# Two-layer trunk: gated feed-forwards around a three-branch token mixer, then RMS norm

A Trainium2 kernel in Tile, and a series of changes to it. Each change is traced through the code, then its result is given.

`trunk_kernel` keeps the activations in `xs` and walks a list of phases, feed-forward or mixer, for two layers. Weight units arrive by `nc.sync` DMAs into `raw` tiles and are split into `hi` and `lo` parts, and `form_a` or `form_b` forms each product from three matmuls that accumulate in banks of tag `mm`. Side work such as `x_half`, `branch_c` and `branch_b` is written as generators, which `E.tick` steps between matmuls, so the pacing constants set the code order. Tiles come from pools with a fixed number of slots per tag, and the framework derives semaphores and slot waits from the recorded accesses to each tile. After the last phase the kernel computes `rms`, scales `xs` by it and by `fnorm`, and stores four pieces of `out`.

## The inputs

The reference program's inputs, by name, type and shape:

~~~text
x: float32 [1, 256, 1024]
ffn1_norm: float32 [2, 1024]
ffn1_w_in: float32 [2, 1024, 4096]
ffn1_w_out: float32 [2, 2048, 1024]
mix_norm: float32 [2, 1024]
w_in: float32 [2, 1024, 7636]
b_gate: float32 [2, 3072]
b_forget: float32 [2, 8]
conv_w: float32 [2, 4, 1536]
a_log: float32 [2, 4]
dt_bias: float32 [2, 4]
delta_norm: float32 [2, 128]
w_branch_a: float32 [2, 512, 1024]
w_branch_b: float32 [2, 512, 1024]
w_branch_c: float32 [2, 512, 1024]
w_out: float32 [2, 1024, 1024]
ffn2_norm: float32 [2, 1024]
ffn2_w_in: float32 [2, 1024, 4096]
ffn2_w_out: float32 [2, 2048, 1024]
final_norm: float32 [1024]
~~~

## The kernel

This version passes the check below. Parts that the changes do not touch are left out, as marked.

~~~python
from contextlib import ExitStack
import numpy as np
import concourse.bass as bass
import concourse.tile as tile
from concourse import mybir
from concourse._compat import with_exitstack
F32 = mybir.dt.float32
F32R = mybir.dt.float32r
AF = mybir.ActivationFunctionType
OP = mybir.AluOpType
AX = mybir.AxisListType
P = 128
D = 1024
T = 256
KD = D // P
DEPTH = 2
FFN = 2 * D
BW = D // 2
CD = 128
EPS = 1e-6
L2_EPS = 1e-6
NEG = -1e30
GONE = -3e38
TOPK = T // 4
UK = 2
UN = 512
SCOLS = 468
S_IQ, S_IK, S_AK, S_AV, S_IW, S_BF, S_CB, S_CA = 0, 256, 320, 384, 448, 452, 460, 464
LEVELS = (16,)
C_ID, C_TRI, C_MASK, C_MASKT, C_LVL = 0, 128, 384, 640, 768
C_ROPE = C_LVL + 128 * len(LEVELS)
C_SEL = C_ROPE + 32
C_D16 = C_SEL + 10
C_O16 = C_D16 + 128
C_E16 = C_O16 + 128
N_CONST = C_E16 + 16
P_NORM, P_CONV = 0, 24
N_PAR = 72
R_DN, R_ALOG, R_DT, R_BF = 0, 128, 132, 136
N_ROW = 144
LOG1P = [1.0 / (2 * i + 1) for i in range(9)]
CP = 0.6
CADD = 1
SEQ = (("g", 0), ("g", 1), ("b", 0), ("g", 2), ("b", 1), ("b", 2))
PACE = 0.6
OFF = 1000
EOFF = 1000
GD = 3.0
LIM = 3.0
class Engine:
    def __init__(self, emit, engine, fixed, per):
        self.emit, self.engine, self.fixed, self.per, self.t = emit, engine, fixed, per, 0.0
    def __getattr__(self, name):
        f = getattr(self.engine, name)
        def call(*args, **kw):
            aps = [a for a in (*args, *kw.values()) if hasattr(a, "shape")]
            n = max(int(np.prod(a.shape[1:])) for a in aps)
            per = self.per
            if kw.get("op") == OP.pow:
                per = 0.17
            e = self.emit
            cost = self.fixed + per * n
            self.t = max(self.t, e.t) + cost
            e.chain = max(self.t, e.chain + cost + (0.0 if e.last is self else 0.15))
            e.last = self
            e.fin = max(e.fin, e.chain)
            return f(*args, **kw)
        return call
class Emit:
    def __init__(self, tc, raw_pool, hl_pool, units, n_raw, n_hl):
# ... lines 71 to 73 left out
        self.units, self.n_raw, self.n_hl = units, n_raw, n_hl
        self.t = self.fin = self.chain = 0.0
        self.last = None
        self.limit = LIM
# ... lines 78 to 83 left out
    def issue_dma(self):
        i = self.dma_i
        if i < len(self.units):
            ap, n = self.units[i]
            r = self.raw_pool.tile([P, UK, UN], F32, name=f"raw{i}", tag="raw")
            self.nc.sync.dma_start(r[:, :, :n], ap)
            self.raw[i] = r
            self.dma_i += 1
    def split(self):
# ... lines 93 to 97 left out
        hi = self.hl_pool.tile([P, UK, UN], F32R, name=f"hi{i}", tag="hi")
        lo = self.hl_pool.tile([P, UK, UN], F32R, name=f"lo{i}", tag="lo")
# ... lines 100 to 105 left out
    def next_unit(self):
        while self.split_i < min(self.used + self.n_hl, len(self.units)):
            self.split()
        self.used += 1
        return self.parts.pop(self.used - 1)
    def mm(self, out, lhsT, rhs, start=True, stop=True, cost=0.218):
        self.nc.tensor.matmul(out, lhsT, rhs, start=start, stop=stop, skip_group_check=True)
        self.t += cost
    def tr(self, out, in_, ident):
        self.nc.tensor.transpose(out, in_, ident)
        self.t += 0.11
    def add(self, gen, rank=0, pace=PACE):
        task = [self.t, gen, self.t, rank, pace]
        self.tasks.append(task)
        self.tasks.sort(key=lambda a: a[3])
        return task
    def run(self, gen):
        task = self.add(gen)
        self.step(task)
        return task
    def step(self, task):
        self.fin, self.chain, self.last = self.t, self.t, None
        try:
            d = next(task[1]) or 0.0
            task[2] = max(task[2], self.fin + 0.25) + d
            task[0] = self.t + task[4] * max(task[2] - self.t, 0.0)
        except StopIteration:
            self.tasks = [a for a in self.tasks if a is not task]
    def live(self, task):
        return any(a is task for a in self.tasks)
    def tick(self):
        for task in list(self.tasks):
            if max(self.V.t, self.S.t) > self.t + self.limit:
                return
            if task[0] <= self.t and self.live(task):
                self.step(task)
    def finish(self, task):
        while self.live(task):
            self.step(task)
    def finish_all(self):
        while self.tasks:
            self.step(min(self.tasks, key=lambda a: a[0]))
@with_exitstack
def trunk_kernel(ctx: ExitStack, tc: tile.TileContext, x, consts, par, rows, bgate, fnorm,
                 wf1i, wf1o, wf2i, wf2o, wmx, wms, wbr, wmo, out, phases=None, dbg=None):
    nc = tc.nc
    if phases is None:
        phases = [(p, l) for l in range(DEPTH) for p in ("f1", "m", "f2")]
    cp = ctx.enter_context(tc.tile_pool(name="cp", bufs=1))
    rawp = ctx.enter_context(tc.tile_pool(name="rawp", bufs=4))
    hlp = ctx.enter_context(tc.tile_pool(name="hlp", bufs=3))
    wk = ctx.enter_context(tc.tile_pool(name="wk", bufs=2))
    dp = ctx.enter_context(tc.tile_pool(name="dp", bufs=2, space=bass.MemoryType.DRAM))
    ps = ctx.enter_context(tc.tile_pool(name="ps", bufs=4, space=bass.MemoryType.PSUM))
    pa = ctx.enter_context(tc.tile_pool(name="pa", bufs=2, space=bass.MemoryType.PSUM))
    pc = ctx.enter_context(tc.tile_pool(name="pc", bufs=2, space=bass.MemoryType.PSUM))
    units = []
    for p, l in phases:
        if p == "m":
            for c in (0, 1, 2, "s", 3, 7, 4, 5, 6, *SEQ):
                if c == "s":
                    units += [(wms[l, u], SCOLS) for u in range(4)]
                elif isinstance(c, tuple) and c[0] == "g":
                    units += [(wmx[l, 8 + 2 * c[1] + n, u], UN) for n in range(2) for u in range(4)]
                elif isinstance(c, tuple):
                    units += [(wbr[l, c[1], n, u], UN) for n in range(2) for u in range(2)]
                else:
                    units += [(wmx[l, c, u], UN) for u in range(4)]
            units += [(wmo[l, n, u], UN) for h in range(2) for n in range(2) for u in (2 * h, 2 * h + 1)]
        else:
            wi, wo = (wf1i, wf1o) if p == "f1" else (wf2i, wf2o)
            units += [(wi[l, c, u], UN) for c in range(8) for u in range(4)]
            units += [(wo[l, c, u], UN) for c in range(2) for u in range(8)]
    E = Emit(tc, rawp, hlp, units, 4, 3)
    V, S, G = E.V, E.S, E.G
    xs = cp.tile([P, 2, D], F32, name="xs")
    for tb in range(2):
        nc.sync.dma_start(xs[:, tb, :], x[tb])
    cst = cp.tile([P, N_CONST], F32, name="cst")
    nc.scalar.dma_start(cst, consts)
    prm = cp.tile([P, DEPTH, N_PAR], F32, name="prm")
    nc.scalar.dma_start(prm, par)
    for _ in range(4):
        E.issue_dma()
    row = cp.tile([P, DEPTH, N_ROW], F32, name="row")
    nc.scalar.dma_start(row, bass.AP(tensor=rows.tensor, offset=rows.offset,
                                     ap=[[0, P], [N_ROW, DEPTH], [1, N_ROW]]))
    ident = cst[:, C_ID:C_ID + P]
    tri1 = cst[:, C_TRI:C_TRI + 2 * P]
    ones = cst[:, C_TRI + P:C_TRI + 2 * P]
    mask = cst[:, C_MASK:C_MASK + 2 * P]
    maskT = cst[:, C_MASKT:C_MASKT + P]
    mhalf = cp.tile([P, 8], F32, name="mhalf")
    V.memset(mhalf, -0.5)
    phalf = cp.tile([P, 8], F32, name="phalf")
    V.memset(phalf, 0.5)
    has_m = any(p == "m" for p, _ in phases)
    if has_m:
        ohr = cp.tile([P, 8], F32R, name="ohr")
        V.tensor_copy(ohr, cst[:, C_SEL + 2:C_SEL + 10])
    def k4(name, dt=F32):
        return wk.tile([P, 1024], dt, name=name, tag="k4", bufs=21)
    def ktiles(name, n):
        return [v3(k4(name, F32R), 4) for _ in range(n)]
    def kt(s, k, n=1):
        return s[k // 4][:, k % 4, :] if n == 1 else s[k // 4][:, k % 4:k % 4 + n, :]
    def kt32(s, k, n=1):
        a = s[k // 4].bitcast(F32)
        return a[:, k % 4, :] if n == 1 else a[:, k % 4:k % 4 + n, :]
    def v3(t, a):
        return t.rearrange("p (a b) -> p a b", a=a)
    def sumsq(ssq, n):
        for tb in range(2):
            sq = wk.tile([P, 512], F32, name="sq", tag="k2", bufs=6)
            S.activation(sq, xs[:, tb, n * 512:(n + 1) * 512], AF.Square,
                                 accum_out=ssq[:, tb, n:n + 1])
    def rms(ssq):
        r = wk.tile([P, 2], F32, name="rstd", tag="rstd", bufs=2)
        V.tensor_tensor(r, ssq[:, :, 0], ssq[:, :, 1], op=OP.add)
        V.tensor_scalar(r, r, 1.0 / D, EPS, op0=OP.mult, op1=OP.add)
        G.tensor_tensor(out=r, in0=r, in1=mhalf[:, :2], op=OP.pow)
        return r
    def x_half(nrm, n, xh, xl, ssq):
        sumsq(ssq, n)
        yield
        for j in range(2):
            pt = (pa if j else pc).tile([P, 2, T], F32, name="xt", tag="s")
            for i in range(2):
                k = 4 * n + 2 * j + i
                for tb in range(2):
                    E.tr(pt[:, i, tb * P:(tb + 1) * P], xs[:, tb, k * P:(k + 1) * P], ident)
            for i in range(2):
                k = 4 * n + 2 * j + i
                gain = nrm[:, k:k + 1]
                S.activation(kt(xh, k), pt[:, i, :], AF.Identity, scale=gain)
                V.scalar_tensor_tensor(kt(xl, k), pt[:, i, :], gain, kt32(xh, k),
                                               op0=OP.mult, op1=OP.subtract)
    def new_xt():
        xh, xl = ktiles("xh", 2), ktiles("xl", 2)
        ssq = wk.tile([P, 2, 2], F32, name="ssq", tag="ssq", bufs=2)
        return xh, xl, ssq
    def form_a(pt, sh, sl, ks, wh, wl, n, first, last):
        for tb in range(2):
            t0 = tb * P
            for i in range(UK):
                k = ks + i
                a, b = first and i == 0, last and i == UK - 1
                E.mm(pt[tb][:, :n], kt(sh, k)[:, t0:t0 + P], wh[:, i, :n], a, False, 0.216)
                E.mm(pt[tb][:, :n], kt(sh, k)[:, t0:t0 + P], wl[:, i, :n], False, False, 0.216)
                E.mm(pt[tb][:, :n], kt(sl, k)[:, t0:t0 + P], wh[:, i, :n], False, b, 0.216)
                E.tick()
    def form_b(pt, sh, sl, ks, wh, wl, first, last):
        for m in range(4):
            o = pt[m // 2][:, (m % 2) * T:(m % 2 + 1) * T]
            m0 = m * P
            for i in range(UK):
                k = ks + i
                a, b = first and i == 0 and m % 2 == 0, last and i == UK - 1
                E.mm(o, wh[:, i, m0:m0 + P], kt(sh, k), a, False, 0.109)
                E.mm(o, wh[:, i, m0:m0 + P], kt(sl, k), False, False, 0.109)
                E.mm(o, wl[:, i, m0:m0 + P], kt(sh, k), False, b, 0.109)
            E.tick()
    def banks(name):
        return [ps.tile([P, 512], F32, name=name, tag="mm") for _ in range(2)]
    def gemm(sh, sl, form, n=UN, need=()):
        pt = banks("pt")
        for u in range(KD // UK):
            wh, wl = E.next_unit()
            for uu, task in need:
                if uu == u:
                    E.finish(task)
            if form == "a":
                form_a(pt, sh, sl, u * UK, wh, wl, n, u == 0, u == KD // UK - 1)
            else:
                form_b(pt, sh, sl, u * UK, wh, wl, u == 0, u == KD // UK - 1)
        return pt
    def ffn_act(pt, c, rs, hh, hl):
        h = []
        for tb in range(2):
            th = wk.tile([P, T], F32, name="th", tag="k1", bufs=5)
            S.activation(th, pt[tb][:, :T], AF.Tanh, scale=rs[:, 2 + tb:3 + tb])
            a = wk.tile([P, T], F32, name="ha", tag="k1", bufs=5)
            V.scalar_tensor_tensor(a, th, 1.0, pt[tb][:, :T], op0=OP.add, op1=OP.mult)
            b = wk.tile([P, T], F32, name="hb", tag="k1", bufs=5)
            V.scalar_tensor_tensor(b, pt[tb][:, T:], rs[:, 4 + tb:5 + tb], a, op0=OP.mult, op1=OP.mult)
            h.append(b)
        yield
        tp = (pa if c % 2 else pc).tile([P, 2, T], F32, name="hT", tag="s")
        for i in range(2):
            for tb in range(2):
                E.tr(tp[:, i, tb * P:(tb + 1) * P], h[tb][:, i * P:(i + 1) * P], ident)
        S.activation(kt(hh, 2 * c, 2), tp, AF.Copy)
        V.tensor_tensor(kt(hl, 2 * c, 2), tp, kt32(hh, 2 * c, 2), op=OP.subtract)
    def norm_gain(i, l):
        return prm[:, l, P_NORM + 8 * i:P_NORM + 8 * (i + 1)]
    def next_norm(pi):
        if pi + 1 < len(phases):
            p, l = phases[pi + 1]
            return norm_gain({"f1": 0, "m": 1, "f2": 2}[p], l)
        return None
    def ffn(pi, st):
        xh, xl, ssq, tasks = st
        hh, hl = ktiles("hh", 4), ktiles("hl", 4)
        nxt = next_norm(pi)
        htask = []
        rs = None
        for c in range(8):
            need = [(0, tasks[0]), (2, tasks[1])] if c == 0 else ()
            pt = gemm(xh, xl, "a", need=need)
            if c == 0:
                r = rms(ssq)
                rs = wk.tile([P, 6], F32, name="rs", tag="rs")
                V.tensor_scalar(rs[:, 2:4], r, 0.5, None, op0=OP.mult)
                V.tensor_tensor(rs[:, 4:6], rs[:, 2:4], r, op=OP.mult)
            htask.append(E.run(ffn_act(pt, c, rs, hh, hl)))
        new = new_xt()
        ntasks = []
        for n in range(2):
            pt = banks("po")
            for u in range(8):
                wh, wl = E.next_unit()
                E.finish(htask[u])
                form_a(pt, hh, hl, u * UK, wh, wl, UN, u == 0, u == 7)
            for tb in range(2):
                xn = xs[:, tb, n * 512:(n + 1) * 512]
                V.scalar_tensor_tensor(xn, pt[tb], 0.5, xn, op0=OP.mult, op1=OP.add)
            if nxt is not None:
                ntasks.append(E.run(x_half(nxt, n, new[0], new[1], new[2])))
            else:
                sumsq(new[2], n)
        return (*new, ntasks)
    def k2(name):
        return wk.tile([P, 512], F32, name=name, tag="k2", bufs=6)
    def tiny(name, n, bufs=2):
        return wk.tile([P, n], F32, name=name, tag="t_" + name, bufs=bufs)
    def rows_bc(r, name):
        pt = pa.tile([P, 512], F32, name="bc", tag="s")
        for tb in range(2):
            E.tr(pt[:, tb * P:(tb + 1) * P], r[:, tb:tb + 1].to_broadcast([P, P]), ident)
        o = wk.tile([P, T], F32, name=name, tag=name, bufs=1)
        S.activation(o, pt[:, :T], AF.Copy)
        return o
    def conv_evac(pt, xpad, rbc):
        for j in range(2):
            V.tensor_tensor(xpad[:, 2 * j:2 * j + 2, 3:], v3(pt[j], 2),
                                    rbc[:, None, :].to_broadcast([P, 2, T]), op=OP.mult)
    def conv(xpad, cw, blk, fm):
        f = v3(fm, 4)
        for m in range(4):
            w = lambda i: cw[:, 4 * (blk + m) + i:4 * (blk + m) + i + 1]
            S.activation(f[:, m, :], xpad[:, m, 0:T], AF.Copy, scale=w(0))
            for i in range(1, 4):
                V.scalar_tensor_tensor(f[:, m, :], xpad[:, m, i:i + T], w(i), f[:, m, :],
                                               op0=OP.mult, op1=OP.add)
            yield
        for j in range(2):
            s = slice(j * 512, (j + 1) * 512)
            th = k2("cth")
            S.activation(th, fm[:, s], AF.Tanh)
            V.scalar_tensor_tensor(fm[:, s], th, 1.0, fm[:, s], op0=OP.add, op1=OP.mult)
            yield
    def gates_small(l, sm, gd):
        rw = row[:, l]
        bc = lambda a, b: rw[:, None, a:b].to_broadcast([P, 2, b - a])
        z = tiny("z", 24)
        zv = v3(z, 2)
        V.tensor_tensor(zv[:, :, :8], sm[:, :, S_BF:S_BF + 8], bc(R_BF, R_BF + 8), op=OP.add)
# ... lines 373 to 403 left out
        pt = pc.tile([P, 512], F32, name="gc", tag="s")
# ... lines 405 to 414 left out
    def branch_c(l, qkv, gd, hh, hl, need):
# ... lines 416 to 421 left out
        for t in range(2):
            pt = pc.tile([P, 512], F32, name="gr", tag="s")
# ... lines 424 to 427 left out
            for h in range(4):
                c = 4 * t + h
                S.activation(e[:, h * P:(h + 1) * P], e[:, h * P:(h + 1) * P], AF.Exp,
                                     bias=gd["ngc"][:, c:c + 1])
            eT.append(e)
            yield
        nT, wT = k4("nT"), k4("wT")
        sc = tiny("sc", 8)
        junk = tiny("junk", P)
        for t in range(2):
            for hp in range(2):
                pt = pc.tile([P, 2, 2, P], F32, name="gq", tag="s")
# ... lines 440 to 444 left out
                for i in range(2):
                    c = 4 * t + 2 * hp + i
                    V.scalar_tensor_tensor(junk, pt[:, i, 0, :], 1.0, ident, op0=OP.mult, op1=OP.mult,
                                                   accum_out=ssk[:, c:c + 1])
                c = 4 * t + 2 * hp
                s = sc[:, c:c + 2]
# ... lines 451 to 453 left out
                for i in range(2):
                    ee = eT[t][:, (2 * hp + i) * P:(2 * hp + i + 1) * P]
                    for j, dst in ((0, nT), (1, wT)):
                        V.scalar_tensor_tensor(dst[:, (c + i) * P:(c + i + 1) * P], pt[:, i, j, :],
                                                       sc[:, c + i:c + i + 1], ee, op0=OP.mult, op1=OP.mult)
                yield
        rk = tiny("rk", 8)
        G.tensor_tensor(out=rk, in0=ssk, in1=phalf, op=OP.pow)
        kdf = tiny("kdf", 4)
        V.tensor_tensor(kdf, gd["kdec"], sc[:, :4], op=OP.mult)
        aq = tiny("aq", 8)
        for t in range(2):
            pt = pc.tile([P, 512], F32, name="qt", tag="s")
            for h in range(4):
                E.tr(pt[:, h * P:(h + 1) * P], q4[:, h, t * P:(t + 1) * P], ident)
            for h in range(4):
                c = 4 * t + h
                S.activation(junk, pt[:, h * P:(h + 1) * P], AF.Square, accum_out=aq[:, c:c + 1])
            yield
        V.tensor_scalar(aq, aq, L2_EPS, CD * EPS, op0=OP.add, op1=OP.mult)
        rv, kd = k4("rv"), k2("kd")
        for t in range(2):
            pt = pc.tile([P, 512], F32, name="vt", tag="s")
            for h in range(4):
                E.tr(pt[:, h * P:(h + 1) * P], vv4[:, h, t * P:(t + 1) * P], ident)
            for h in range(4):
                c = 4 * t + h
                S.activation(rv[:, c * P:(c + 1) * P], pt[:, h * P:(h + 1) * P], AF.Copy,
                                     scale=rk[:, c:c + 1])
            yield
        pt = pc.tile([P, 512], F32, name="kt", tag="s")
        for h in range(4):
            E.tr(pt[:, h * P:(h + 1) * P], kk4[:, h, 0:P], ident)
        for h in range(4):
            S.activation(kd[:, h * P:(h + 1) * P], pt[:, h * P:(h + 1) * P], AF.Copy, scale=kdf[:, h:h + 1])
        yield
        Z, X, T1 = k4("Z"), k4("X"), k4("T1")
        half = lambda a, t: a[:, t * 512:(t + 1) * 512]
        nd, nb, zc = k4("nd"), [k4("nb") for _ in range(2)], tiny("zc", P, 1)
        for t in range(2):
            V.tensor_tensor(v3(half(nd, t), 4), v3(half(nT, t), 4),
                            cst[:, None, C_O16:C_O16 + P].to_broadcast([P, 4, P]), op=OP.mult)
        cp16 = tiny("cp16", P, 1)
        V.tensor_reduce(v3(cp16, 8), nd.rearrange("p (q k r) -> p q r k", q=8, k=8), axis=AX.X, op=OP.add)
        G.tensor_copy(v3(zc, 8), cst[:, None, C_E16:C_E16 + 16].to_broadcast([P, 8, 16]))
        dr = dp.tile([P, P], F32, name="dr", tag="dr")
        nc.sync.dma_start(dr, cp16)
        for i in range(2):
            nc.sync.dma_start(nb[i], bass.AP(tensor=dr.tensor, offset=dr.offset + i * 1024,
                                               ap=[[2048, 8], [0, 16], [1, 1024]]))
        yield 4.0
        zv = v3(zc, 8)
        tmp = tiny("ztmp", P, 1)
        for m in range(15):
            k = 15 - m
            G.tensor_tensor(out=v3(tmp, 8)[:, :, :k], in0=nb[m // 8].rearrange("p (m q r) -> p m q r", m=8, q=8)[:, m % 8, :, m + 1:],
                            in1=zv[:, :, m:m + 1].to_broadcast([P, 8, k]), op=OP.mult)
            G.tensor_tensor(out=zv[:, :, m + 1:], in0=zv[:, :, m + 1:], in1=v3(tmp, 8)[:, :, :k], op=OP.subtract)
            if m % 4 == 3:
                yield
        for t in range(2):
            V.tensor_tensor(half(Z, t).rearrange("p (q k r) -> p q k r", q=4, k=8),
                            zv[:, 4 * t:4 * t + 4, None, :].to_broadcast([P, 4, 8, 16]),
                            cst[:, None, C_D16:C_D16 + P].rearrange("p o (k r) -> p o k r", k=8).to_broadcast([P, 4, 8, 16]),
                            op=OP.mult)
            V.transpose(half(X, t), half(Z, t))
        for t in range(2):
            pt = pc.tile([P, 512], F32, name="t1", tag="s")
            for h in range(4):
                c = 4 * t + h
                E.mm(pt[:, h * P:(h + 1) * P], nT[:, c * P:(c + 1) * P], X[:, c * P:(c + 1) * P])
            V.tensor_tensor(v3(half(T1, t), 4), v3(pt, 4),
                            cst[:, None, C_LVL:C_LVL + P].to_broadcast([P, 4, P]), op=OP.mult)
            yield
        for t in range(2):
            pt = pc.tile([P, 512], F32, name="dz", tag="s")
            for h in range(4):
                c = 4 * t + h
                E.mm(pt[:, h * P:(h + 1) * P], T1[:, c * P:(c + 1) * P], Z[:, c * P:(c + 1) * P])
            V.tensor_tensor(half(Z, t), half(Z, t), pt, op=OP.subtract)
            V.transpose(half(X, t), half(Z, t))
            yield
        nv, xv, zv8, tv = v3(nT, 8), v3(X, 8), v3(Z, 8), v3(T1, 8)
        for b in (32, 64):
            tops = range(0, P, 2 * b)
            for src in range(2):
                for r0 in tops:
                    top, bot = slice(r0, r0 + b), slice(r0 + b, r0 + 2 * b)
                    pt = pc.tile([P, 512], F32, name="lv", tag="s")
                    o = v3(pt[:, :8 * b], 8)
# ... lines 544 to 553 left out
            if b == 32:
                pt = pc.tile([P, 512], F32, name="xz", tag="s")
# ... lines 556 to 562 left out
        def solve(t):
            pt = pc.tile([P, 512], F32, name="vh", tag="s")
            for h in range(4):
                c = 4 * t + h
                E.mm(pt[:, h * P:(h + 1) * P], Z[:, c * P:(c + 1) * P], rv[:, c * P:(c + 1) * P])
            S.activation(half(vh, t), pt, AF.Copy)
        def wv(t):
            pt = pc.tile([P, 512], F32, name="wv", tag="s")
            for h in range(4):
                c = 4 * t + h
                E.mm(pt[:, h * P:(h + 1) * P], wT[:, c * P:(c + 1) * P], vh[:, c * P:(c + 1) * P])
            return pt
        solve(0)
        yield
        pt = pc.tile([P, 512], F32, name="st", tag="s")
# ... lines 578 to 583 left out
        pt = pc.tile([P, 512], F32, name="ks", tag="s")
# ... lines 585 to 591 left out
        pt = pc.tile([P, 512], F32, name="qs", tag="s")
# ... lines 593 to 612 left out
        for j in range(2):
            pt = pc.tile([P, 2, T], F32, name="yc", tag="s")
# ... lines 615 to 622 left out
    def rope(t, n0, nh):
        for tb in range(2):
            v = t[:, tb, n0:n0 + 64 * nh].rearrange("p (h d) -> p h d", d=64)
            x1, x2 = v[:, :, 0:8], v[:, :, 8:16]
            c = cst[:, None, C_ROPE + 8 * tb:C_ROPE + 8 * tb + 8].to_broadcast([P, nh, 8])
            s = cst[:, None, C_ROPE + 16 + 8 * tb:C_ROPE + 24 + 8 * tb].to_broadcast([P, nh, 8])
            r = [tiny(f"rp{i}", 64).rearrange("p (h d) -> p h d", d=8)[:, :nh, :] for i in range(4)]
            for o, a, b in ((r[0], x1, c), (r[1], x2, s), (r[2], x2, c), (r[3], x1, s)):
                G.tensor_tensor(out=o, in0=a, in1=b, op=OP.mult)
            G.tensor_tensor(out=x1, in0=r[0], in1=r[1], op=OP.subtract)
            G.tensor_tensor(out=x2, in0=r[2], in1=r[3], op=OP.add)
    def softmax_pv(br, bias, score, pv, hh, hl):
# ... lines 635 to 637 left out
        def logits(j):
            b, p0, npair = jobs[j]
            n = P * (b + 1)
            L = k4("L")
# ... lines 642 to 644 left out
            pts = [pa.tile([P, npair, n], F32, name="lg", tag="s") for _ in range(2)]
# ... lines 646 to 659 left out
        def transposes(j):
            b, p0, npair = jobs[j]
            lv = pr.pop(j)
            ptt[j] = []
            for kb in range(b + 1):
                for h0 in range(0, 2 * npair, 4):
                    pt = pa.tile([P, 512], F32, name="pT", tag="s")
                    for h in range(4):
                        E.tr(pt[:, h * P:(h + 1) * P], lv[:, h0 + h, kb * P:(kb + 1) * P], ident)
                    o = k2("PT")
                    S.activation(o, pt, AF.Copy)
                    ptt[j].append(o)
        def values(j):
            b, p0, npair = jobs[j]
            pts = ptt.pop(j)
            pt = pa.tile([P, npair, P], F32, name="pv", tag="s")
# ... lines 676 to 697 left out
    def branch_a(sm, aq, hh, hl):
# ... lines 699 to 709 left out
        for tb in range(2):
            pt = pa.tile([P, 4, P], F32, name="ti", tag="s")
# ... lines 712 to 719 left out
        for b in range(2):
            n = P * (b + 1)
            r = k4("rel")
            for g in range(2):
                pt = pa.tile([P, 2, T], F32, name="ix", tag="s")
# ... lines 725 to 728 left out
            sc = wk.tile([P, T], F32, name="score", tag="k1", bufs=5)
# ... lines 730 to 743 left out
            bb = wk.tile([P, T], F32, name="selb", tag=f"selb{b}", bufs=1)
# ... lines 745 to 747 left out
            if b == 0:
                for tb in range(2):
                    pt = pa.tile([P, 4, P], F32, name="tq", tag="s")
# ... lines 751 to 753 left out
        def score(o, rr, p, g, b, first):
            E.mm(o, qv[rr, p, b * P:(b + 1) * P], iv[rr, 3, :P * (b + 1)], first, True, cost=0.217 * (b + 1))
        def pv(pt, rows, pe, po, p0, npair, kb, first, last):
            for rr, m in zip(rows, (pe, po)):
                E.mm(pt[rr].rearrange("p a b -> p (a b)"), sm[:, kb, S_AV:S_AV + 64], m, first, last,
                     cost=0.12 * npair)
        yield from softmax_pv(0, lambda b: bias[b][:, :P * (b + 1)], score, pv, hh, hl)
    def branch_b(gd, bq, bk, bv, hh, hl, after):
        E.finish(after)
        pt = pa.tile([P, 512], F32, name="cc", tag="s")
# ... lines 764 to 766 left out
        cr = wk.tile([P, T], F32R, name="cr", tag="cr", bufs=1)
        cq = wk.tile([P, T], F32R, name="cq", tag="cq", bufs=1)
        ct = wk.tile([P, T], F32, name="ct", tag="ct", bufs=1)
# ... lines 770 to 775 left out
        def score(o, rr, p, g, b, first):
            n = P * (b + 1)
            h = 2 * p + g
            E.mm(o, qv[rr, p, b * P:(b + 1) * P], kv[rr, p, :n], first, False, cost=0.217 * (b + 1))
            E.mm(o, ohr[rr, h:h + 1].to_broadcast([64, P]), cr[rr, :n], False, True, cost=0.109)
        def pv(pt, rows, pe, po, p0, npair, kb, first, last):
            for i in range(npair):
                for g, m in enumerate((pe, po)):
                    h = 2 * (p0 + i) + g
                    E.mm(pt[rows[g], i, :], vv[:, kb, 64 * h:64 * h + 64], m[:, i * P:(i + 1) * P],
                         first and i == 0, last, cost=0.135)
        yield from softmax_pv(1, lambda b: mask[:, P * (1 - b):], score, pv, hh, hl)
    def mixer(pi, st):
# ... lines 789 to 792 left out
        cw = wk.tile([P, 48], F32, name="cw", tag="cw", bufs=1)
        S.mul(cw, prm[:, l, P_CONV:P_CONV + 48], 0.5)
        xpads = wk.tile([P, 2, 4, T + 3], F32, name="xpads", tag="mrg", bufs=1)
# ... lines 796 to 798 left out
        for c in range(3):
            pt = gemm(xh, xl, "b", need=[(0, tasks[0]), (2, tasks[1])] if c == 0 else ())
            if c == 0:
# ... lines 802 to 805 left out
                rbc8 = wk.tile([P, T], F32, name="rbc8", tag="rbc8", bufs=1)
# ... lines 807 to 814 left out
        sm = wk.tile([P, 2, SCOLS], F32, name="sm", tag="sm", bufs=1)
# ... lines 816 to 845 left out
        for i in range(2):
            pt = gemm(xh, xl, "b")
            o = k4("bqk")
            with tc.high_priority(offset=EOFF):
                for j in range(2):
                    V.tensor_tensor(v3(o[:, j * 512:(j + 1) * 512], 2), v3(pt[j], 2),
                                            (rbc8, rbc)[i][:, None, :].to_broadcast([P, 2, T]), op=OP.mult)
            bqk.append(o)
        pt = gemm(xh, xl, "a")
        bv = k4("bv")
        with tc.high_priority(offset=EOFF):
            for tb in range(2):
                S.activation(v3(bv, 2)[:, tb, :], pt[tb], AF.Copy, scale=r[:, tb:tb + 1])
        tbb = E.add(branch_b(gd, bqk[0], bqk[1], bv, hh, hl, ta))
        m = wk.tile([P, 2, D], F32, name="mrg", tag="mrg", bufs=1)
        mt = []
        mh, ml = [None] * 2, [None] * 2
        def m_half(n):
            yield
            mh[n], ml[n] = ktiles("mh", 1)[0], ktiles("ml", 1)[0]
            for j in range(2):
                pt = (pa if j else pc).tile([P, 2, T], F32, name="mt", tag="s")
                for i in range(2):
                    k = 4 * n + 2 * j + i
                    for tb in range(2):
                        E.tr(pt[:, i, tb * P:(tb + 1) * P], m[:, tb, k * P:(k + 1) * P], ident)
                k = 4 * n + 2 * j
                S.activation(kt(mh, k, 2), pt, AF.Copy, scale=0.5)
                V.scalar_tensor_tensor(kt(ml, k, 2), pt, 0.5, kt32(mh, k, 2), op0=OP.mult, op1=OP.subtract)
        gates = [[], [], []]
        def gate(br):
            for n in range(2):
                bg = k2("bg")
                nc.sync.dma_start(bg, bass.AP(tensor=bgate.tensor,
                                                offset=bgate.offset + l * 3 * D + br * D + n * 512,
                                                ap=[[0, P], [1, 512]]))
                pt = gemm(xh, xl, "a")
                tt = wk.tile([P, 2, 512], F32, name="gate", tag="gate", bufs=4)
                with tc.high_priority(offset=EOFF):
                    for tb in range(2):
                        V.scalar_tensor_tensor(tt[:, tb, :], pt[tb], r[:, tb:tb + 1], bg, op0=OP.mult, op1=OP.add)
                        S.activation(tt[:, tb, :], tt[:, tb, :], AF.Tanh, scale=0.5)
                gates[br].append(tt)
        def branch(br):
            ts = gates[br]
            E.finish((ta, tbb, tcc)[br])
            for n in range(2):
                pt = banks("pbr")
                for u in range(2):
                    wh, wl = E.next_unit()
                    form_a(pt, hh, hl, 4 * br + UK * u, wh, wl, UN, u == 0, u == 1)
                with tc.high_priority(offset=EOFF):
                    for tb in range(2):
                        mm = m[:, tb, n * 512:(n + 1) * 512]
                        if br == 0:
                            V.scalar_tensor_tensor(mm, ts[n][:, tb, :], 1.0, pt[tb], op0=OP.add, op1=OP.mult)
                        else:
                            tmp = k2("mtmp")
                            V.scalar_tensor_tensor(tmp, ts[n][:, tb, :], 1.0, pt[tb], op0=OP.add, op1=OP.mult)
                            V.tensor_tensor(mm, mm, tmp, op=OP.add)
                if br == 2:
                    mt.append(E.run(m_half(n)))
        for kind, br in SEQ:
            (gate if kind == "g" else branch)(br)
        new = new_xt()
        po = [banks("pmo") for _ in range(2)]
        for h in range(2):
            for n in range(2):
                for u in range(2):
                    wh, wl = E.next_unit()
                    E.finish(mt[h])
                    form_a(po[n], mh, ml, 4 * h + UK * u, wh, wl, UN, h == 0 and u == 0, h == 1 and u == 1)
                if h == 1:
                    for tb in range(2):
                        xn = xs[:, tb, n * 512:(n + 1) * 512]
                        V.tensor_tensor(xn, xn, po[n][tb], op=OP.add)
                    if n == 0:
                        ntasks = [E.run(x_half(nxt, 0, *new)) if nxt is not None else sumsq(new[2], 0)]
        ntasks.append(E.run(x_half(nxt, 1, *new)) if nxt is not None else sumsq(new[2], 1))
        return (*new, ntasks)
    first = new_xt()
    g0 = norm_gain({"f1": 0, "m": 1, "f2": 2}[phases[0][0]], phases[0][1])
    st = (*first, [E.run(x_half(g0, n, *first)) for n in range(2)])
    for pi, (p, l) in enumerate(phases):
        st = ffn(pi, st) if p != "m" else mixer(pi, st)
    E.finish_all()
    r = rms(st[2])
    for n in range(2):
        gf = wk.tile([P, 512], F32, name="gf", tag="k2", bufs=6)
        nc.sync.dma_start(gf, bass.AP(tensor=fnorm.tensor, offset=fnorm.offset + n * 512, ap=[[0, P], [1, 512]]))
        for tb in range(2):
            o = wk.tile([P, 512], F32, name="of", tag="k2", bufs=6)
            V.scalar_tensor_tensor(o, xs[:, tb, n * 512:(n + 1) * 512], r[:, tb:tb + 1], gf,
                                           op0=OP.mult, op1=OP.mult)
            (nc.sync if tb else nc.scalar).dma_start(out[tb, :, n * 512:(n + 1) * 512], o)
def pack(w, n=UN):
    lead = w.shape[:-2]
    k, c = w.shape[-2:]
    w = w.reshape(*lead, k // (UK * P), UK, P, c // n, n)
    a = len(lead)
    return np.ascontiguousarray(w.transpose(*range(a), a + 3, a, a + 2, a + 1, a + 4))
def pack_ffn_in(w):
    l, k, c = w.shape
    w = w.reshape(l, k, 2, 8, c // 16).transpose(0, 1, 3, 2, 4).reshape(l, k, c)
    return pack(w)
def shape_consts():
    c = np.zeros((P, N_CONST), np.float32)
    i = np.arange(P)
    c[:, C_ID:C_ID + P] = np.eye(P)
    c[:, C_TRI:C_TRI + P] = i[:, None] <= i[None, :]
    c[:, C_TRI + P:C_TRI + 2 * P] = 1.0
# ... lines 957 to 962 left out
    c[:, C_D16:C_D16 + P] = i[:, None] // 16 == i[None, :] // 16
    c[:, C_O16:C_O16 + P] = c[:, C_D16:C_D16 + P] - np.eye(P)
    c[:, C_E16:C_E16 + 16] = i[:, None] % 16 == i[None, :16]
    pos = np.arange(T, dtype=np.float32)
    inv = np.power(np.float32(500000.0), -np.arange(0, 16, 2, dtype=np.float32) / np.float32(16))
# ... lines 968 to 998 left out
def kernel(**inputs):
# ... lines 1000 to 1003 left out
    for name, v in layout(inputs).items():
        v = np.ascontiguousarray(v)
        arrays[f"in_{name}"] = v
        args[name] = nc.dram_tensor(f"in_{name}", v.shape, mybir.dt.from_np(v.dtype), kind="ExternalInput").ap()
    out = nc.dram_tensor("out_0", (2, P, D), F32, kind="ExternalOutput").ap()
# ... lines 1009 to 1013 left out
~~~

## The check

Each version is built for the chip and then run in the instruction-level simulator with its race detector on. The run must end, and the outputs must be finite and agree with the reference within bounds. A version can fail by a data race (a PSUM bank conflict among them), a semaphore race, a deadlock, NaN or inf, wrong values, a read of memory that it has not written, or a refusal by the build. The simulator fills memory that was never written with NaN and refuses most reads of bytes that still belong to an earlier tile. Tile gives a tile its slot at its first write; tiles of one tag take their slots in the order in which the code first writes them, while other ready work may be reordered; a deadlock over slots is found when the kernel is built.

## Change 1, to the kernel above

~~~diff
--- before.py
+++ after.py
@@ -39,10 +39,13 @@
 R_DN, R_ALOG, R_DT, R_BF = 0, 128, 132, 136
 N_ROW = 144
 LOG1P = [1.0 / (2 * i + 1) for i in range(9)]
-CP = 0.6
-CADD = 1
+CP = 0.3
+K2 = 6
+K4 = 21
+GB = 2
+CADD = 3
 SEQ = (("g", 0), ("g", 1), ("b", 0), ("g", 2), ("b", 1), ("b", 2))
-PACE = 0.6
+PACE = 1.2
 OFF = 1000
 EOFF = 1000
 GD = 3.0
@@ -204,7 +207,7 @@
         ohr = cp.tile([P, 8], F32R, name="ohr")
         V.tensor_copy(ohr, cst[:, C_SEL + 2:C_SEL + 10])
     def k4(name, dt=F32):
-        return wk.tile([P, 1024], dt, name=name, tag="k4", bufs=21)
+        return wk.tile([P, 1024], dt, name=name, tag="k4", bufs=K4)
     def ktiles(name, n):
         return [v3(k4(name, F32R), 4) for _ in range(n)]
     def kt(s, k, n=1):
@@ -216,7 +219,7 @@
         return t.rearrange("p (a b) -> p a b", a=a)
     def sumsq(ssq, n):
         for tb in range(2):
-            sq = wk.tile([P, 512], F32, name="sq", tag="k2", bufs=6)
+            sq = wk.tile([P, 512], F32, name="sq", tag="k2", bufs=K2)
             S.activation(sq, xs[:, tb, n * 512:(n + 1) * 512], AF.Square,
                                  accum_out=ssq[:, tb, n:n + 1])
     def rms(ssq):
@@ -335,7 +338,7 @@
                 sumsq(new[2], n)
         return (*new, ntasks)
     def k2(name):
-        return wk.tile([P, 512], F32, name=name, tag="k2", bufs=6)
+        return wk.tile([P, 512], F32, name=name, tag="k2", bufs=K2)
     def tiny(name, n, bufs=2):
         return wk.tile([P, n], F32, name=name, tag="t_" + name, bufs=bufs)
     def rows_bc(r, name):
@@ -457,6 +460,20 @@
                         V.scalar_tensor_tensor(dst[:, (c + i) * P:(c + i + 1) * P], pt[:, i, j, :],
                                                        sc[:, c + i:c + i + 1], ee, op0=OP.mult, op1=OP.mult)
                 yield
+        half = lambda a, t: a[:, t * 512:(t + 1) * 512]
+        nd, nb, zc = k4("nd"), [k4("nb") for _ in range(2)], tiny("zc", P, 1)
+        for t in range(2):
+            V.tensor_tensor(v3(half(nd, t), 4), v3(half(nT, t), 4),
+                            cst[:, None, C_O16:C_O16 + P].to_broadcast([P, 4, P]), op=OP.mult)
+        cp16 = tiny("cp16", P, 1)
+        V.tensor_reduce(v3(cp16, 8), nd.rearrange("p (q k r) -> p q r k", q=8, k=8), axis=AX.X, op=OP.add)
+        G.tensor_copy(v3(zc, 8), cst[:, None, C_E16:C_E16 + 16].to_broadcast([P, 8, 16]))
+        dr = dp.tile([P, P], F32, name="dr", tag="dr")
+        nc.sync.dma_start(dr, cp16)
+        for i in range(2):
+            nc.sync.dma_start(nb[i], bass.AP(tensor=dr.tensor, offset=dr.offset + i * 1024,
+                                               ap=[[2048, 8], [0, 16], [1, 1024]]))
+        yield
         rk = tiny("rk", 8)
         G.tensor_tensor(out=rk, in0=ssk, in1=phalf, op=OP.pow)
         kdf = tiny("kdf", 4)
@@ -487,21 +504,6 @@
         for h in range(4):
             S.activation(kd[:, h * P:(h + 1) * P], pt[:, h * P:(h + 1) * P], AF.Copy, scale=kdf[:, h:h + 1])
         yield
-        Z, X, T1 = k4("Z"), k4("X"), k4("T1")
-        half = lambda a, t: a[:, t * 512:(t + 1) * 512]
-        nd, nb, zc = k4("nd"), [k4("nb") for _ in range(2)], tiny("zc", P, 1)
-        for t in range(2):
-            V.tensor_tensor(v3(half(nd, t), 4), v3(half(nT, t), 4),
-                            cst[:, None, C_O16:C_O16 + P].to_broadcast([P, 4, P]), op=OP.mult)
-        cp16 = tiny("cp16", P, 1)
-        V.tensor_reduce(v3(cp16, 8), nd.rearrange("p (q k r) -> p q r k", q=8, k=8), axis=AX.X, op=OP.add)
-        G.tensor_copy(v3(zc, 8), cst[:, None, C_E16:C_E16 + 16].to_broadcast([P, 8, 16]))
-        dr = dp.tile([P, P], F32, name="dr", tag="dr")
-        nc.sync.dma_start(dr, cp16)
-        for i in range(2):
-            nc.sync.dma_start(nb[i], bass.AP(tensor=dr.tensor, offset=dr.offset + i * 1024,
-                                               ap=[[2048, 8], [0, 16], [1, 1024]]))
-        yield 4.0
         zv = v3(zc, 8)
         tmp = tiny("ztmp", P, 1)
         for m in range(15):
@@ -511,6 +513,7 @@
             G.tensor_tensor(out=zv[:, :, m + 1:], in0=zv[:, :, m + 1:], in1=v3(tmp, 8)[:, :, :k], op=OP.subtract)
             if m % 4 == 3:
                 yield
+        Z, X, T1 = k4("Z"), k4("X"), k4("T1")
         for t in range(2):
             V.tensor_tensor(half(Z, t).rearrange("p (q k r) -> p q k r", q=4, k=8),
                             zv[:, 4 * t:4 * t + 4, None, :].to_broadcast([P, 4, 8, 16]),
@@ -875,12 +878,12 @@
         gates = [[], [], []]
         def gate(br):
             for n in range(2):
-                bg = k2("bg")
+                bg = wk.tile([P, 512], F32, name="bg", tag="bg", bufs=2)
                 nc.sync.dma_start(bg, bass.AP(tensor=bgate.tensor,
                                                 offset=bgate.offset + l * 3 * D + br * D + n * 512,
                                                 ap=[[0, P], [1, 512]]))
                 pt = gemm(xh, xl, "a")
-                tt = wk.tile([P, 2, 512], F32, name="gate", tag="gate", bufs=4)
+                tt = wk.tile([P, 2, 512], F32, name="gate", tag="gate", bufs=GB)
                 with tc.high_priority(offset=EOFF):
                     for tb in range(2):
                         V.scalar_tensor_tensor(tt[:, tb, :], pt[tb], r[:, tb:tb + 1], bg, op0=OP.mult, op1=OP.add)
@@ -931,10 +934,10 @@
     E.finish_all()
     r = rms(st[2])
     for n in range(2):
-        gf = wk.tile([P, 512], F32, name="gf", tag="k2", bufs=6)
+        gf = wk.tile([P, 512], F32, name="gf", tag="k2", bufs=K2)
         nc.sync.dma_start(gf, bass.AP(tensor=fnorm.tensor, offset=fnorm.offset + n * 512, ap=[[0, P], [1, 512]]))
         for tb in range(2):
-            o = wk.tile([P, 512], F32, name="of", tag="k2", bufs=6)
+            o = wk.tile([P, 512], F32, name="of", tag="k2", bufs=K2)
             V.scalar_tensor_tensor(o, xs[:, tb, n * 512:(n + 1) * 512], r[:, tb:tb + 1], gf,
                                            op0=OP.mult, op1=OP.mult)
             (nc.sync if tb else nc.scalar).dma_start(out[tb, :, n * 512:(n + 1) * 512], o)
~~~

The change moves the `nd`, `nb`, `zc` and `dr` work of `branch_c` earlier, allocates `Z`, `X` and `T1` after the substitution loop, gives `bg` its own tag, sets the `gate` tag's bufs to `GB` = 2, and retunes pacing. Two things are to be checked: whether `k4` slots free up in the new first-write order, and whether each `gate` tile obtains a slot without waiting on later work.

After the move, `branch_c` first writes, after `nT` and `wT`, the `k4` tiles `nd`, `nb[0]`, `nb[1]`, `rv`, `Z`, `X`, `T1` in this order. `nd` is last read by `V.tensor_reduce`, and the `nb` tiles by the 15-step loop on `G`, whose other operands `zc` and `tmp` have tags of their own. `Z` is written from `zv`, after that loop. These three slots come back without needing any later `k4` tile.

Each `gate(br)` creates 2 `gate` tiles, and `SEQ` runs gates 0 and 1 before branch 0. Gate 0 fills both slots, and its tiles are last read in `branch(0)` as `ts[n][:, tb, :]`. Gate 1's first tile gets no slot, so its two `mm` banks stay unread. Its second `gemm` takes the other two: 4 of 4 are held.

`banks("pbr")` in `branch(0)` needs free `mm` banks before `ts[0]` can be read. The gate write waits for that read, the read for `pbr`, and `pbr` for the gate write. The circle is closed; `bg`, `hi` and `raw` tiles queue behind it.

Verdict: it deadlocks.

Result: the version deadlocked.

~~~text
DeadlockException: Deadlock detected!
Tile bg_3580 (needed by I-3581, InstDMACopy from kernel.py::882) is waiting for a slot of tag 'bg' (without tag= or offset=, a tile's tag is its name) of pool 'wk' (bufs=2); all of that tag's slots are held by bg_3302, bg_3419.
Tile gate_3414 (needed by I-3415, InstTensorScalarPtr from kernel.py::70) is waiting for a slot of tag 'gate' (without tag= or offset=, a tile's tag is its name) of pool 'wk' (bufs=2); all of that tag's slots are held by gate_3164, gate_3297.
Tile hi103_3520 (needed by I-3522, InstActivation from kernel.py::70) is waiting for a slot of tag 'hi' of pool 'hlp' (bufs=3); all of that tag's slots are held by hi100_3459, hi101_3477, hi102_3502.
[cut]
~~~

## Change 2, to the kernel above

~~~diff
--- before.py
+++ after.py
@@ -39,10 +39,13 @@
 R_DN, R_ALOG, R_DT, R_BF = 0, 128, 132, 136
 N_ROW = 144
 LOG1P = [1.0 / (2 * i + 1) for i in range(9)]
-CP = 0.6
-CADD = 1
+CP = 0.5
+K2 = 6
+K4 = 21
+GB = 4
+CADD = 3
 SEQ = (("g", 0), ("g", 1), ("b", 0), ("g", 2), ("b", 1), ("b", 2))
-PACE = 0.6
+PACE = 0.9
 OFF = 1000
 EOFF = 1000
 GD = 3.0
@@ -204,7 +207,7 @@
         ohr = cp.tile([P, 8], F32R, name="ohr")
         V.tensor_copy(ohr, cst[:, C_SEL + 2:C_SEL + 10])
     def k4(name, dt=F32):
-        return wk.tile([P, 1024], dt, name=name, tag="k4", bufs=21)
+        return wk.tile([P, 1024], dt, name=name, tag="k4", bufs=K4)
     def ktiles(name, n):
         return [v3(k4(name, F32R), 4) for _ in range(n)]
     def kt(s, k, n=1):
@@ -216,7 +219,7 @@
         return t.rearrange("p (a b) -> p a b", a=a)
     def sumsq(ssq, n):
         for tb in range(2):
-            sq = wk.tile([P, 512], F32, name="sq", tag="k2", bufs=6)
+            sq = wk.tile([P, 512], F32, name="sq", tag="k2", bufs=K2)
             S.activation(sq, xs[:, tb, n * 512:(n + 1) * 512], AF.Square,
                                  accum_out=ssq[:, tb, n:n + 1])
     def rms(ssq):
@@ -335,7 +338,7 @@
                 sumsq(new[2], n)
         return (*new, ntasks)
     def k2(name):
-        return wk.tile([P, 512], F32, name=name, tag="k2", bufs=6)
+        return wk.tile([P, 512], F32, name=name, tag="k2", bufs=K2)
     def tiny(name, n, bufs=2):
         return wk.tile([P, n], F32, name=name, tag="t_" + name, bufs=bufs)
     def rows_bc(r, name):
@@ -457,6 +460,20 @@
                         V.scalar_tensor_tensor(dst[:, (c + i) * P:(c + i + 1) * P], pt[:, i, j, :],
                                                        sc[:, c + i:c + i + 1], ee, op0=OP.mult, op1=OP.mult)
                 yield
+        half = lambda a, t: a[:, t * 512:(t + 1) * 512]
+        nd, nb, zc = k4("nd"), [k4("nb") for _ in range(2)], tiny("zc", P, 1)
+        for t in range(2):
+            V.tensor_tensor(v3(half(nd, t), 4), v3(half(nT, t), 4),
+                            cst[:, None, C_O16:C_O16 + P].to_broadcast([P, 4, P]), op=OP.mult)
+        cp16 = tiny("cp16", P, 1)
+        V.tensor_reduce(v3(cp16, 8), nd.rearrange("p (q k r) -> p q r k", q=8, k=8), axis=AX.X, op=OP.add)
+        V.tensor_copy(v3(zc, 8), cst[:, None, C_E16:C_E16 + 16].to_broadcast([P, 8, 16]))
+        dr = dp.tile([P, P], F32, name="dr", tag="dr")
+        nc.sync.dma_start(dr, cp16)
+        for i in range(2):
+            nc.sync.dma_start(nb[i], bass.AP(tensor=dr.tensor, offset=dr.offset + i * 1024,
+                                               ap=[[2048, 8], [0, 16], [1, 1024]]))
+        yield
         rk = tiny("rk", 8)
         G.tensor_tensor(out=rk, in0=ssk, in1=phalf, op=OP.pow)
         kdf = tiny("kdf", 4)
@@ -487,30 +504,16 @@
         for h in range(4):
             S.activation(kd[:, h * P:(h + 1) * P], pt[:, h * P:(h + 1) * P], AF.Copy, scale=kdf[:, h:h + 1])
         yield
-        Z, X, T1 = k4("Z"), k4("X"), k4("T1")
-        half = lambda a, t: a[:, t * 512:(t + 1) * 512]
-        nd, nb, zc = k4("nd"), [k4("nb") for _ in range(2)], tiny("zc", P, 1)
-        for t in range(2):
-            V.tensor_tensor(v3(half(nd, t), 4), v3(half(nT, t), 4),
-                            cst[:, None, C_O16:C_O16 + P].to_broadcast([P, 4, P]), op=OP.mult)
-        cp16 = tiny("cp16", P, 1)
-        V.tensor_reduce(v3(cp16, 8), nd.rearrange("p (q k r) -> p q r k", q=8, k=8), axis=AX.X, op=OP.add)
-        G.tensor_copy(v3(zc, 8), cst[:, None, C_E16:C_E16 + 16].to_broadcast([P, 8, 16]))
-        dr = dp.tile([P, P], F32, name="dr", tag="dr")
-        nc.sync.dma_start(dr, cp16)
-        for i in range(2):
-            nc.sync.dma_start(nb[i], bass.AP(tensor=dr.tensor, offset=dr.offset + i * 1024,
-                                               ap=[[2048, 8], [0, 16], [1, 1024]]))
-        yield 4.0
         zv = v3(zc, 8)
         tmp = tiny("ztmp", P, 1)
         for m in range(15):
             k = 15 - m
-            G.tensor_tensor(out=v3(tmp, 8)[:, :, :k], in0=nb[m // 8].rearrange("p (m q r) -> p m q r", m=8, q=8)[:, m % 8, :, m + 1:],
+            V.tensor_tensor(out=v3(tmp, 8)[:, :, :k], in0=nb[m // 8].rearrange("p (m q r) -> p m q r", m=8, q=8)[:, m % 8, :, m + 1:],
                             in1=zv[:, :, m:m + 1].to_broadcast([P, 8, k]), op=OP.mult)
-            G.tensor_tensor(out=zv[:, :, m + 1:], in0=zv[:, :, m + 1:], in1=v3(tmp, 8)[:, :, :k], op=OP.subtract)
+            V.tensor_tensor(out=zv[:, :, m + 1:], in0=zv[:, :, m + 1:], in1=v3(tmp, 8)[:, :, :k], op=OP.subtract)
             if m % 4 == 3:
                 yield
+        Z, X, T1 = k4("Z"), k4("X"), k4("T1")
         for t in range(2):
             V.tensor_tensor(half(Z, t).rearrange("p (q k r) -> p q k r", q=4, k=8),
                             zv[:, 4 * t:4 * t + 4, None, :].to_broadcast([P, 4, 8, 16]),
@@ -875,7 +878,7 @@
         gates = [[], [], []]
         def gate(br):
             for n in range(2):
-                bg = k2("bg")
+                bg = wk.tile([P, 512], F32, name="bg", tag="bg", bufs=2)
                 nc.sync.dma_start(bg, bass.AP(tensor=bgate.tensor,
                                                 offset=bgate.offset + l * 3 * D + br * D + n * 512,
                                                 ap=[[0, P], [1, 512]]))
~~~

The change moves the `nd`, `nb`, `zc` and `dr` work of `branch_c` earlier, runs the substitution on `V`, allocates `Z`, `X` and `T1` after it, gives `bg` its own tag, and retunes pacing. Two things are to be checked: whether the 21 `k4` slots free up in the new first-write order, and whether `nb` holds the data read back from `dr` before `V` reads it.

After `nT` and `wT`, `branch_c` now first writes `k4` tiles in the order `nd`, `nb[0]`, `nb[1]`, `rv`, `Z`, `X`, `T1`; before, `rv` preceded `nd`. `nd` is last read by `V.tensor_reduce`, and both `nb` tiles by the 15-step loop. That loop uses only `nb`, `zc` and `tmp`, and the latter two have tags of their own. Whatever generator is stepped in between, these three slots are released without a later `k4` tile. `Z` is written from `zv`, after the loop, so `Z`, `X` and `T1` take three slots after three were returned.

`cp16` goes to `dr` by one DMA, and two DMAs read it back. The Trainium skill's DMA page says that a shared queue does not order such a pair and that the completion semaphore does; the recorded write and reads of `dr` give that wait, and another stands before `V` reads `nb`. Partition 16a+b of `nb[i]` receives rows 16a+8i to 16a+8i+7, ending at element 7·2048+1024+1023 = 16383, the last of `dr`. Step `m` picks `nb[m // 8]` and row `m % 8`, so each read finds its row.

Verdict: it passes the check.

Result: the version passed the check.

## Change 3, on top of change 2

~~~diff
--- before.py
+++ after.py
@@ -181,19 +181,22 @@
             units += [(wo[l, c, u], UN) for c in range(2) for u in range(8)]
     E = Emit(tc, rawp, hlp, units, 4, 3)
     V, S, G = E.V, E.S, E.G
+    ident = cp.tile([P, P], F32, name="ident")
+    nc.sync.dma_start(ident, consts[:, C_ID:C_ID + P])
     xs = cp.tile([P, 2, D], F32, name="xs")
-    for tb in range(2):
-        nc.sync.dma_start(xs[:, tb, :], x[tb])
+    prm = cp.tile([P, DEPTH, N_PAR], F32, name="prm")
+    for n in range(2):
+        for tb in range(2):
+            nc.sync.dma_start(xs[:, tb, n * 512:(n + 1) * 512], x[tb, :, n * 512:(n + 1) * 512])
+        if n == 0:
+            nc.sync.dma_start(prm, par)
+        E.issue_dma()
+        E.issue_dma()
     cst = cp.tile([P, N_CONST], F32, name="cst")
-    nc.scalar.dma_start(cst, consts)
-    prm = cp.tile([P, DEPTH, N_PAR], F32, name="prm")
-    nc.scalar.dma_start(prm, par)
-    for _ in range(4):
-        E.issue_dma()
+    nc.sync.dma_start(cst, consts)
     row = cp.tile([P, DEPTH, N_ROW], F32, name="row")
-    nc.scalar.dma_start(row, bass.AP(tensor=rows.tensor, offset=rows.offset,
-                                     ap=[[0, P], [N_ROW, DEPTH], [1, N_ROW]]))
-    ident = cst[:, C_ID:C_ID + P]
+    nc.sync.dma_start(row, bass.AP(tensor=rows.tensor, offset=rows.offset,
+                                   ap=[[0, P], [N_ROW, DEPTH], [1, N_ROW]]))
     tri1 = cst[:, C_TRI:C_TRI + 2 * P]
     ones = cst[:, C_TRI + P:C_TRI + 2 * P]
     mask = cst[:, C_MASK:C_MASK + 2 * P]
@@ -883,7 +886,7 @@
                                                 offset=bgate.offset + l * 3 * D + br * D + n * 512,
                                                 ap=[[0, P], [1, 512]]))
                 pt = gemm(xh, xl, "a")
-                tt = wk.tile([P, 2, 512], F32, name="gate", tag="gate", bufs=4)
+                tt = wk.tile([P, 2, 512], F32, name="gate", tag="gate", bufs=GB)
                 with tc.high_priority(offset=EOFF):
                     for tb in range(2):
                         V.scalar_tensor_tensor(tt[:, tb, :], pt[tb], r[:, tb:tb + 1], bg, op0=OP.mult, op1=OP.add)
@@ -934,10 +937,10 @@
     E.finish_all()
     r = rms(st[2])
     for n in range(2):
-        gf = wk.tile([P, 512], F32, name="gf", tag="k2", bufs=6)
+        gf = wk.tile([P, 512], F32, name="gf", tag="k2", bufs=K2)
         nc.sync.dma_start(gf, bass.AP(tensor=fnorm.tensor, offset=fnorm.offset + n * 512, ap=[[0, P], [1, 512]]))
         for tb in range(2):
-            o = wk.tile([P, 512], F32, name="of", tag="k2", bufs=6)
+            o = wk.tile([P, 512], F32, name="of", tag="k2", bufs=K2)
             V.scalar_tensor_tensor(o, xs[:, tb, n * 512:(n + 1) * 512], r[:, tb:tb + 1], gf,
                                            op0=OP.mult, op1=OP.mult)
             (nc.sync if tb else nc.scalar).dma_start(out[tb, :, n * 512:(n + 1) * 512], o)
~~~

The change loads `ident` into its own tile, splits the `xs` load into column halves interleaved with `prm` and the first weight units, issues the start-up loads from `nc.sync`, and uses `GB` and `K2` for bufs. Two things are to be checked: whether `ident`, `xs`, `prm` and `cst` are fully written before their first reads, and whether `E.issue_dma` still fills `raw` in unit order within its slots.

`ident` is filled from `consts[:, C_ID:C_ID + P]`, the same 128 columns that it named inside `cst`. The four `xs` loads cover `n` and `tb` in 0 and 1 with 512 columns each, which is 2 × 1024 without gap or overlap. `prm`, `cst` and `row` each have one whole-tile DMA. `sumsq(ssq, n)` and the transposes of `x_half` read exactly half `n`, `gain` reads `prm`, and `ohr` reads `cst`. All five tiles sit in `cp` under their own names, and each read depends on the DMA that wrote its bytes. The wait is for the full completion count, which the Trainium skill's DMA page gives as the sign that all data landed, so sharing the `nc.sync` queue is not what orders them.

`issue_dma` takes `i = self.dma_i` and increments it. Two calls for each of two values of `n` fetch units 0, 1, 2, 3, as the loop over `range(4)` did. `rawp` has 4 slots, so these four tiles wait for no release. `GB` is 4 and `K2` is 6, equal to the literals they replace, so those tags keep their slots.

Verdict: it passes the check.

Result: the version passed the check.

## Change 4, on top of change 2

~~~diff
--- before.py
+++ after.py
@@ -39,13 +39,13 @@
 R_DN, R_ALOG, R_DT, R_BF = 0, 128, 132, 136
 N_ROW = 144
 LOG1P = [1.0 / (2 * i + 1) for i in range(9)]
-CP = 0.5
+CP = 0.3
 K2 = 6
 K4 = 21
-GB = 4
+GB = 2
 CADD = 3
 SEQ = (("g", 0), ("g", 1), ("b", 0), ("g", 2), ("b", 1), ("b", 2))
-PACE = 0.9
+PACE = 0.6
 OFF = 1000
 EOFF = 1000
 GD = 3.0
@@ -467,7 +467,7 @@
                             cst[:, None, C_O16:C_O16 + P].to_broadcast([P, 4, P]), op=OP.mult)
         cp16 = tiny("cp16", P, 1)
         V.tensor_reduce(v3(cp16, 8), nd.rearrange("p (q k r) -> p q r k", q=8, k=8), axis=AX.X, op=OP.add)
-        V.tensor_copy(v3(zc, 8), cst[:, None, C_E16:C_E16 + 16].to_broadcast([P, 8, 16]))
+        G.tensor_copy(v3(zc, 8), cst[:, None, C_E16:C_E16 + 16].to_broadcast([P, 8, 16]))
         dr = dp.tile([P, P], F32, name="dr", tag="dr")
         nc.sync.dma_start(dr, cp16)
         for i in range(2):
@@ -883,7 +883,7 @@
                                                 offset=bgate.offset + l * 3 * D + br * D + n * 512,
                                                 ap=[[0, P], [1, 512]]))
                 pt = gemm(xh, xl, "a")
-                tt = wk.tile([P, 2, 512], F32, name="gate", tag="gate", bufs=4)
+                tt = wk.tile([P, 2, 512], F32, name="gate", tag="gate", bufs=GB)
                 with tc.high_priority(offset=EOFF):
                     for tb in range(2):
                         V.scalar_tensor_tensor(tt[:, tb, :], pt[tb], r[:, tb:tb + 1], bg, op0=OP.mult, op1=OP.add)
@@ -934,10 +934,10 @@
     E.finish_all()
     r = rms(st[2])
     for n in range(2):
-        gf = wk.tile([P, 512], F32, name="gf", tag="k2", bufs=6)
+        gf = wk.tile([P, 512], F32, name="gf", tag="k2", bufs=K2)
         nc.sync.dma_start(gf, bass.AP(tensor=fnorm.tensor, offset=fnorm.offset + n * 512, ap=[[0, P], [1, 512]]))
         for tb in range(2):
-            o = wk.tile([P, 512], F32, name="of", tag="k2", bufs=6)
+            o = wk.tile([P, 512], F32, name="of", tag="k2", bufs=K2)
             V.scalar_tensor_tensor(o, xs[:, tb, n * 512:(n + 1) * 512], r[:, tb:tb + 1], gf,
                                            op0=OP.mult, op1=OP.mult)
             (nc.sync if tb else nc.scalar).dma_start(out[tb, :, n * 512:(n + 1) * 512], o)
~~~

The change sets `GB` to 2 and applies it to the `gate` tag, moves the `zc` copy from `V` to `G`, uses `K2` in the output loop, and lowers `CP` and `PACE`. Two things are to be checked: whether each `gate` tile obtains a slot without waiting on work ordered behind it, and whether the `G` write of `zc` completes before `V` reads and updates it.

`gate(0)` and `gate(1)` stand before `branch(0)` in `SEQ`, and each creates 2 tiles of tag `gate`. With `GB` = 2, gate 0 takes both slots. Its tiles are last read in `branch(0)`, where `ts[n][:, tb, :]` is multiplied with `pt[tb]`.

Gate 1's first `V.scalar_tensor_tensor` into `tt` needs a third slot. While it waits, the two `mm` banks of its `gemm` stay held; the next `gemm` takes the remaining two, so 4 of 4 are gone. `banks("pbr")` then finds none, the branch matmuls cannot start, and the read that would free a `gate` slot never comes. The gate write waits for the branch read, the branch read for `pbr`, `pbr` for the gate write. Gate 1 also keeps both `bg` slots, and the units split for `branch(0)` fill the 3 `hi` slots, so later loads queue behind.

`zc` is written once by `G.tensor_copy` and then read and updated only by `V`, in the loop and in the write of `Z` after it. That is a recorded dependency between two engines, so `V` waits for the copy to complete. This place holds; the build stops at the gate circle.

Verdict: it deadlocks.

Result: the version deadlocked.

~~~text
DeadlockException: Deadlock detected!
Tile bg_3580 (needed by I-3581, InstDMACopy from kernel.py::882) is waiting for a slot of tag 'bg' (without tag= or offset=, a tile's tag is its name) of pool 'wk' (bufs=2); all of that tag's slots are held by bg_3338, bg_3419.
Tile gate_3414 (needed by I-3415, InstTensorScalarPtr from kernel.py::70) is waiting for a slot of tag 'gate' (without tag= or offset=, a tile's tag is its name) of pool 'wk' (bufs=2); all of that tag's slots are held by gate_3169, gate_3333.
Tile pbr_3500 (needed by I-3508, InstMatmult from kernel.py::115) is waiting for a slot of tag 'mm' of pool 'ps' (bufs=4); all of that tag's slots are held by pt_3340, pt_3341, pt_3421, pt_3422.
[cut]
~~~
